# Hybrid trunk: retention and state-space mixers, each followed by an MLP

A Trainium2 kernel in raw Bass, and a series of changes to it. Each change is traced through the code, then its result is given.

SyncE streams weight chunks into a ring of four `w_raw` slots. ScalarE copies each chunk to `w_hi`, VectorE writes the remainder to `w_lo`, and TensorE multiplies both; `raw_full`, `hi_ready`, `lo_ready` and `chunk_done` order this ring, with ScalarE and VectorE running `LEAD` = 3 chunks ahead. Activations reach the channel layout through transposes ("fills") into the four `banks` of PSUM; `bank_full` announces a fill, ScalarE splits off its high part, VectorE its low part, and `consumed` releases the bank. Block results collect in `gemm`, are drained by ScalarE and VectorE under the `drained` semaphores, and return to the residual `h` through post-norm steps on VectorE and GpSimd. The layers are a retention mixer, an MLP, a state-space mixer and a second MLP, after which `h` is stored to `out`.

## The inputs

The reference program's inputs, by name, type and shape:

~~~text
x: float32 [1, 256, 2048]
norm_mix_pre: float32 [2, 2048]
norm_mix_post: float32 [2, 2048]
norm_ffn_pre: float32 [2, 2048]
norm_ffn_post: float32 [2, 2048]
ret_w_in: float32 [1, 2048, 12288]
ret_gn_w: float32 [1, 4096]
ret_w_out: float32 [1, 4096, 2048]
ssd_w_in: float32 [1, 2048, 10304]
ssd_conv_w: float32 [1, 4, 6144]
ssd_conv_b: float32 [1, 6144]
ssd_dt_bias: float32 [1, 64]
ssd_a_log: float32 [1, 64]
ssd_d: float32 [1, 64]
ssd_norm_w: float32 [1, 4096]
ssd_w_out: float32 [1, 4096, 2048]
mlp_w_up: float32 [2, 2048, 8192]
mlp_w_down: float32 [2, 8192, 2048]
~~~

## The kernel

This version passes the check below. Parts that the changes do not touch are left out, as marked.

~~~python
from contextlib import ExitStack
import numpy as np
import concourse.bass as bass
from concourse import mybir
ALU = mybir.AluOpType
ACT = mybir.ActivationFunctionType
AX_X = mybir.AxisListType.X
F32 = mybir.dt.float32
F32R = mybir.dt.float32r
BF16 = mybir.dt.bfloat16
P = 128
SEQ = 256
T = SEQ // P
D = 2048
KT = D // P
NB = 512
CH = 8
CK = KT // CH
RAW = 4
SPLIT = 4
LEAD = 3
NBANK = 4
DECAY_CHUNK = 64
HEADS = 8
DK = 256
DV = 512
PAIRS = HEADS // 2
INNER = 4096
GROUPS = 8
SHEADS = 64
HPG = SHEADS // GROUPS
HD = 64
TAPS = 4
CONV_KT = 48
FF_GROUPS = 4
RMS_EPS = 1e-6
GN_EPS = 1e-5
# ... lines 38 to 41 left out
F_RET = F_ROW0 + 1
F_PHASE1 = F_RET + 12 * PAIRS
F_PHASE2 = F_PHASE1 + 8
F_DT = F_PHASE2 + 8
# ... lines 46 to 48 left out
F_GTAIL = F_G1 + 12 * (GROUPS - 1)
F_PHASE3 = F_GTAIL + 5
F_PHASE = (F_PHASE0, F_PHASE1, F_PHASE2, F_PHASE3)
COL_FFN = 32
COL_PRE = (0, COL_FFN, 16, COL_FFN + 16)
COL_GN = 64
COL_SN = 96
COL_CONV = 128
NCOLS = COL_CONV + (TAPS + 1) * CONV_KT
CONST_LOADS = 6
class Fill:
    def __init__(self, static, turns=0):
        self.bank = static % NBANK
        self.full = turns * NBANK + (static + 1)
        self.turn = turns + static // NBANK
        self.static, self.turns = static, turns
    def __add__(self, n):
        return Fill(self.static + n, self.turns)
def squares_before(k):
    return 8 * k + (2 * GROUPS if k > 4 else 0)
def residual_source(k, b, t, drained, mw_ready):
    if k % 4 == 1:
        return drained[b % 2], 4 * ((B_RET_OUT if k == 1 else B_SSD_OUT) + b // 2) + 2 * (t + 1)
    return mw_ready, 8 * (k // 4) + 2 * b + t + 1
def pool_from(k):
    return 5 if k == 7 else 2
def residual_counts(k, j):
    f = pool_from(k)
    return ((2 + 8) * (k // 2) + j + 1 + min(j + 1, f), (8 - 2) * (k // 2) + max(j + 1 - f, 0))
class Steps:
    def __init__(self):
        self.base, self.n = 0, 0
    def next(self):
        self.n += 1
        return self.base + self.n
    def loop(self, i, per):
        self.start, self.per = self.base + self.n, per
        self.base, self.n = i * per + self.start, 0
    def end(self, times):
        assert self.n == self.per, (self.n, self.per)
        self.base, self.n = self.start + times * self.per, 0
def hybrid_trunk(nc, x, norm_mix_pre, norm_mix_post, norm_ffn_pre, norm_ffn_post, ret_w_in, ret_gn_w,
                 ret_w_out, ssd_w_in, ssd_conv_w, ssd_conv_b, ssd_dt_bias, ssd_a_log, ssd_d, ssd_norm_w,
                 ssd_w_out, mlp_w_up, mlp_w_down, rot_cos, rot_sin, ret_decay, masks, out):
    with ExitStack() as ctx:
        def sb(name, shape, dt=F32):
            return ctx.enter_context(nc.sbuf_tensor(name, shape, dt))
        def sem(name):
            return ctx.enter_context(nc.semaphore(name))
# ... lines 98 to 109 left out
        var = sb("var", [P, 8, T])
        std = sb("std", [P, 8, T])
        rstd = sb("rstd", [P, 8, T])
        inv_ms = sb("inv_ms", [P, 2, T])
        rms_row = sb("rms_row", [P, SEQ])
        bn = sb("bn", [P, 4, 6])
        mv = sb("mv", [P, 4, 2])
        waited = sb("waited", [P, 1])
        head_var = sb("head_var", [P, 4])
        head_std = sb("head_std", [P, 4])
        head_rstd = sb("head_rstd", [P, 4])
        group_ssq = sb("group_ssq", [P, T])
        group_var = sb("group_var", [P, T])
        group_std = sb("group_std", [P, T])
        group_rstd = sb("group_rstd", [P, T])
        junk = sb("junk", [P, T, NB], BF16)
        arena = sb("arena", [P, 13568])
        def part(at, *shape):
            n = int(np.prod(shape))
            v = arena[:, at:at + n]
            if len(shape) == 2:
                v = v.rearrange("p (a b) -> p a b", a=shape[0])
            if len(shape) == 3:
                v = v.rearrange("p (a b c) -> p a b c", a=shape[0], b=shape[1])
            return v
        cos_t = part(0, SEQ)
        sin_t = part(SEQ, SEQ)
        rms_cols0 = part(512, T, P)
        rot_a = part(1024, 2, NB)
# ... lines 139 to 144 left out
        decay = part(9984, 2, 384)
        rows = part(10752, 4, P)
        acc = part(0, T, D)
        mw = part(4096, T, D)
# ... lines 149 to 151 left out
        ct = part(2048, GROUPS, SEQ)
        pre = part(4096, 2, NB)
        conv = part(5120, 4, SEQ)
        yoff = part(5120, NB)
        yy = part(6144, T, NB)
        xdt = part(7168, T, NB)
        xoff = part(8192, NB)
        sz = part(8704, T, NB)
        mm = part(9728, 4, NB)
        cb = part(11776, 3, P)
        bcg = part(12160, 2, SEQ)
        dt_raw = part(12288, KT, SHEADS)
        dt = part(12672, T, SHEADS)
        da = part(12800, T, SHEADS)
        edge = part(12928, 2, SHEADS)
        woff = part(13056, SHEADS)
        d_bc = part(13312, SHEADS)
        a_bc = part(13376, SHEADS)
        dtb_bc = part(13440, SHEADS)
        gcol = part(13504, TAPS + 1, 4)
        dt_t = part(7168, SEQ)
        rms_cols2 = part(7424, T, P)
        dx, de, ds_, ds2, dp = (part(6144 + 128 * i, T, SHEADS) for i in range(5))
        gemm = ctx.enter_context(nc.psum_tensor("gemm", [P, 2, T, NB], F32))
        banks = ctx.enter_context(nc.psum_tensor("banks", [P, NBANK, NB], F32))
# ... lines 177 to 182 left out
        pre_full, mask_full, const_full, cols_full, cols_ready = sem("pre_full"), sem("mask_full"), sem("const_full"), sem("cols_full"), sem("cols_ready")
        rot_full, ssdc_full = sem("rot_full"), sem("ssdc_full")
        decay_full, wpost_full, dtw_full = sem("decay_full"), sem("wpost_full"), sem("dtw_full")
        ut_hi_ready, yt_hi_ready, ht_hi_ready = sem("ut_hi_ready"), sem("yt_hi_ready"), sem("ht_hi_ready")
        h_dve_ready, h_pool_ready, squares_done = sem("h_dve_ready"), sem("h_pool_ready"), sem("squares_done")
        var_ready, std_ready, rstd_ready = sem("var_ready"), sem("std_ready"), sem("rstd_ready")
        dve_step, pool_step = sem("dve_step"), sem("pool_step")
        rot_done, head_var_ready, head_std_ready = sem("rot_done"), sem("head_var_ready"), sem("head_std_ready")
        head_rstd_ready, y_scaled = sem("head_rstd_ready"), sem("y_scaled")
        rms_cols_ready, ht_lo_ready = sem("rms_cols_ready"), sem("ht_lo_ready")
        conv_done = sem("conv_done")
        squared, acc_zero, mw_ready = sem("squared"), sem("acc_zero"), sem("mw_ready")
        dtw_hi_ready, dtw_lo_ready = sem("dtw_hi_ready"), sem("dtw_lo_ready")
        dt_abs, dt_exp, a_exp, da_ready = sem("dt_abs"), sem("dt_exp"), sem("a_exp"), sem("da_ready")
        woff_ready, conv_silu, bcg_ready = sem("woff_ready"), sem("conv_silu"), sem("bcg_ready")
        da_masked, m_done, x_ready, gated = sem("da_masked"), sem("m_done"), sem("x_ready"), sem("gated")
        group_var_ready = sem("group_var_ready")
        group_std_ready, group_rstd_ready = sem("group_std_ready"), sem("group_rstd_ready")
        group_scaled, out_done = sem("group_scaled"), sem("out_done")
        def residual_half(engine, k, j, t):
            ready, n = residual_source(k, j // 2, t, drained, mw_ready)
            engine.wait_ge(ready, n)
            c = slice(SEQ * j, SEQ * (j + 1))
            if engine is nc.gpsimd:
                n = pool_steps.next()
                engine.tensor_tensor(mw[:, t, c], mw[:, t, c], rstd[:, k, t:t + 1].to_broadcast([P, SEQ]), ALU.mult
                                     ).then_inc(pool_step, 1)
                engine.wait_ge(pool_step, n)
                engine.tensor_tensor(h[:, t, c], h[:, t, c], mw[:, t, c], ALU.add).then_inc(h_pool_ready, 1)
            else:
                engine.scalar_tensor_tensor(out=h[:, t, c], in0=mw[:, t, c], scalar=rstd[:, k, t:t + 1], in1=h[:, t, c],
                                            op0=ALU.mult, op1=ALU.add).then_inc(h_dve_ready, 1)
        def wait_h(engine, k, j):
            n_dve, n_pool = residual_counts(k, j)
            engine.wait_ge(h_dve_ready, n_dve)
            if n_pool > 0:
                engine.wait_ge(h_pool_ready, n_pool)
        w_in_v = ret_w_in[0].rearrange("(k p) n -> p k n", p=P)
        w_ro_v = ret_w_out[0].rearrange("(k p) n -> p k n", p=P)
        w_si_v = ssd_w_in[0].rearrange("(k p) n -> p k n", p=P)
        w_so_v = ssd_w_out[0].rearrange("(k p) n -> p k n", p=P)
        w_up_v = [mlp_w_up[i].rearrange("(k p) n -> p k n", p=P) for i in range(2)]
        w_dn_v = [mlp_w_down[i].rearrange("(k p) n -> p k n", p=P) for i in range(2)]
        pool_steps = Steps()
        block = ctx.enter_context(nc.Block())
        @block.sync
        def _(sp):
            def load_unit(u, w, kt0, col):
                for c in range(CH):
                    free = u * CH + (c - RAW + 1)
                    if not isinstance(free, int) or free > 0:
                        sp.wait_ge(lo_ready, free)
                    sp.dma_start(w_raw[:, c % RAW, :, :],
                                 w[:, bass.ds(kt0 + CK * c, CK), bass.ds(col, NB)]
                                 ).then_inc(raw_full[c % RAW], 16)
            def load_pair(p):
                u = p * 6 + U_RET
                load_unit(u, w_in_v, 0, p * 512)
                if not isinstance(p, int):
                    f = Fill(F_RET + 3, (p - 1) * 3)
                    sp.wait_ge(consumed[f.bank], f.turn + 1)
                sp.dma_start(decay, ret_decay[:, bass.ds(p * 768, 768)].rearrange("p (a b) -> p a b", a=2)
                             ).then_inc(decay_full, 16)
                load_unit(u + 1, w_in_v, 0, p * 512 + 2048)
                for i in range(2):
                    load_unit(u + (2 + i), w_in_v, 0, p * 1024 + (4096 + 512 * i))
                for i in range(2):
                    load_unit(u + (4 + i), w_in_v, 0, p * 1024 + (8192 + 512 * i))
            def load_out(u0, w):
                for b in range(4):
                    for half in range(2):
                        load_unit(u0 + 2 * b + half, w, KT * half, NB * b)
            def load_mlp(u0, layer):
                with sp.Fori(0, FF_GROUPS) as g:
                    for j in range(4):
                        load_unit(g * 8 + (u0 + j), w_up_v[layer], 0, g * 2048 + NB * j)
                    for j in range(4):
                        load_unit(g * 8 + (u0 + 4 + j), w_dn_v[layer], g * KT, NB * j)
            sp.dma_start(mask[:, :, :], masks.rearrange("p (a b) -> p a b", a=3)).then_inc(mask_full, 16)
            for i in range(4):
                sp.dma_start(h[:, :, NB * i:NB * (i + 1)],
                             x[0].rearrange("(t p) d -> p t d", p=P)[:, :, NB * i:NB * (i + 1)]
                             ).then_inc(x_full[i], 16)
            load_pair(0)
            with sp.Fori(1, PAIRS) as p:
                load_pair(p)
            load_out(U_RET_OUT, w_ro_v)
            load_mlp(U_MLP0, 0)
            for k, col in enumerate((8192, 8704, 9216, 9728)):
                load_unit(U_SSD + k, w_si_v, 0, col)
            with sp.Fori(1, GROUPS + 1) as g1:
                load_unit(g1 * 2 + (U_SSD + 2), w_si_v, 0, g1 * NB + (INNER - NB))
                load_unit(g1 * 2 + (U_SSD + 3), w_si_v, 0, g1 * NB + (-NB))
            load_out(U_SSD_OUT, w_so_v)
            load_mlp(U_MLP1, 1)
            for i in range(4):
                wait_h(sp, 7, 2 * i + 1)
                sp.dma_start(out[0].rearrange("(t p) d -> p t d", p=P)[:, :, NB * i:NB * (i + 1)],
                             h[:, :, NB * i:NB * (i + 1)]).then_inc(out_done, 16)
            sp.wait_ge(out_done, 64)
        @block.tensor
        def _(pe):
            def chunk(u, c, hi, lo, kt0, par, start, stop):
                pe.wait_ge(lo_ready, u * CH + (c + 1))
                s = c % SPLIT
                for kk in range(CK):
# ... lines 289 to 298 left out
            def chunk_t(u, c, par):
                pe.wait_ge(lo_ready, u * CH + (c + 1))
                s = c % SPLIT
                for kk in range(CK):
# ... lines 303 to 309 left out
                mm_.then_inc(chunk_done, 1)
            def unit(u, par, turn, hi=ut_hi, lo=ut_lo, kt0=0, start=True, stop=True, turned=False, before={}, after_={}):
                if start and (not isinstance(turn, int) or turn > 0):
                    pe.wait_ge(drained[par], turn * 4)
                for c in range(CH):
                    for f in before.get(c, ()):
                        f()
                    if turned:
                        chunk_t(u, c, par)
                    else:
                        chunk(u, c, hi, lo, kt0, par, start, stop)
                    for f in after_.get(c, ()):
                        f()
            def unit_t(u, par, turn, before={}, after_={}):
                unit(u, par, turn, turned=True, before=before, after_=after_)
            def free(f):
                if not isinstance(f.turn, int) or f.turn > 0:
                    pe.wait_ge(consumed[f.bank], f.turn)
            def turn_to_channels(f, src):
                free(f)
                for kk in range(2):
# ... lines 331 to 334 left out
            def norm_fill(phase, j):
                if phase == 0:
                    pe.wait_ge(x_full[j // 2], 16)
                else:
                    wait_h(pe, 2 * phase - 1, j)
                turn_to_channels(Fill(F_PHASE[phase] + j),
                                 lambda t, kk: h[:, t, P * (2 * j + kk):P * (2 * j + kk + 1)])
            def ut_ready(phase, j):
                f = Fill(F_PHASE[phase] + j)
                pe.wait_ge(consumed[f.bank], f.turn + 1)
            def columns(loaded, n_loaded, parts):
                pe.wait_ge(loaded, n_loaded)
                at = 0
                for i, n in enumerate(parts):
                    tr = pe.transpose(gemm[:, 1, 0, at:at + n], rows[0:n, i, :], ident[0:n, 0:n])
                    at += n
                tr.then_inc(cols_full, 1)
            def first_unit(phase, u, turn, more={}):
                for j in range(2):
                    norm_fill(phase, j)
                if phase == 0:
                    columns(pre_full, 16, (COL_FFN,))
                aft = {c: [lambda c=c: norm_fill(phase, c + 3)] for c in range(5)}
                aft[0].insert(0, lambda: norm_fill(phase, 2))
                if phase == 0:
                    aft[2] += [lambda: pe.wait_ge(cols_ready, 1), lambda: columns(const_full, 16 * CONST_LOADS, (128, 96, 96, 48))]
                for c, fs in more.items():
                    aft[c] = aft.get(c, []) + list(fs)
                unit_t(u, 0, turn, before={c: [lambda c=c: ut_ready(phase, c)] for c in range(CH)}, after_=aft)
            def rms_fill(f, n, src):
                pe.wait_ge(rms_cols_ready, n)
                free(f)
                for t in range(T):
                    tr = pe.transpose(banks[:, f.bank, P * t:P * (t + 1)], src[:, t, :], ident)
                tr.then_inc(bank_full, 1)
            def scores(p, f, hh):
# ... lines 371 to 392 left out
            def heads_out(f, p, hh):
                pe.wait_ge(y_scaled, p * 4 + 2 * (hh + 1))
                for j in range(2):
                    turn_to_channels(f + (2 * hh + j),
                                     lambda t, kk: sg[:, hh, t, P * (2 * j + kk):P * (2 * j + kk + 1)])
            def pair_fill(p, idx):
                return Fill(F_RET + idx, p * 3)
# ... lines 400 to 408 left out
            def pair_tail(p):
                return {5: [lambda: heads_out(pair_fill(p, 8), p, 0)], 7: [lambda: heads_out(pair_fill(p, 8), p, 1)]}
            pe.wait_ge(mask_full, 16)
            first_unit(0, U_RET, B_RET)
            pe.wait_ge(cols_ready, 2)
            pair_rest(0)
            with pe.Fori(1, PAIRS) as p:
                unit_t(p * 6 + U_RET, 0, p * 3 + B_RET, after_=pair_tail(p - 1))
                pair_rest(p)
            def yt_wait(f):
                return [lambda: pe.wait_ge(consumed[f.bank], f.turn + 1)]
            def out_projection(u0, b0, tail0, tail1, waits0, waits1):
                for b in range(4):
                    unit(u0 + 2 * b, b % 2, b0 + b // 2, yt_hi, yt_lo, 0, True, False,
                         after_=tail0 if b == 0 else {}, before=waits0 if b == 0 else {})
                    unit(u0 + 2 * b + 1, b % 2, b0 + b // 2, yt_hi, yt_lo, KT, False, True,
                         after_=tail1 if b == 0 else {}, before=waits1 if b == 0 else {})
            out_projection(
                U_RET_OUT, B_RET_OUT, pair_tail(3), {},
                {0: [w for j in range(4) for w in yt_wait(pair_fill(2, 8 + j))]},
                {4 + j: yt_wait(pair_fill(3, 8 + j)) for j in range(4)})
            def mlp(phase, u0, b0):
                def hidden_wait(g, c):
                    pe.wait_ge(ht_lo_ready, (g + (phase // 2) * FF_GROUPS) * 8 + (c + 1))
                def rest(g):
# ... lines 434 to 436 left out
                    unit(u + 4, 0, b + 2, yt_hi, yt_lo,
                         before={c: [lambda c=c: hidden_wait(g, c)] for c in range(CH)})
                    for j in range(1, 4):
                        unit(u + 4 + j, j % 2, b + 2 + j // 2, yt_hi, yt_lo)
# ... lines 441 to 468 left out
            def decay_sums():
                pe.wait_ge(da_ready, 1)
                f = Fill(F_DECAY)
                free(f)
# ... lines 473 to 507 left out
            def group_out(g, f):
                pe.wait_ge(group_scaled, g * 2 + 2)
                for i in range(2):
                    turn_to_channels(f + i, lambda t, kk: yy[:, t, P * (2 * i + kk):P * (2 * i + kk + 1)])
# ... lines 512 to 523 left out
                def gf(idx):
                    return Fill(F_G1 + idx, (g - 1) * 3)
# ... lines 526 to 541 left out
        def _(act):
            def slot(u, c):
                u, c = u + (c + LEAD) // CH, (c + LEAD) % CH
                if isinstance(u, int) and u >= U_END:
                    return
                act.wait_ge(raw_full[c % RAW], (u * 2 + (c // RAW + 1)) * 16)
                freed = u * CH + (c - SPLIT + 1)
                if not isinstance(freed, int) or freed > 0:
                    act.wait_ge(chunk_done, freed)
                act.activation(w_hi[:, c % SPLIT, :, :], w_raw[:, c % RAW, :, :], ACT.Copy
                               ).then_inc(hi_ready, 1)
            def unit(u, at={}):
                for c in range(CH):
                    slot(u, c)
                    for f in at.get(c, ()):
                        f()
            def block_done(u):
                act.wait_ge(chunk_done, u * CH + CH)
            def split_fill(f, dst, k, col, ready):
                act.wait_ge(bank_full, f.full)
                if col is None:
# ... lines 563 to 568 left out
                s_.then_inc(ready, 1)
            def square(src, t, total, n):
                if not isinstance(n, int) or n >= T:
                    act.wait_ge(squares_done, n - (T - 1))
                act.activation(junk[:, t, :], src, ACT.Square, accum_out=total).then_inc(squares_done, 1)
            def norm_hi(phase, j):
                split_fill(Fill(F_PHASE[phase] + j), ut_hi, 2 * j, COL_PRE[phase] + 2 * j, ut_hi_ready)
            def squares(phase, b):
                if phase == 0:
                    act.wait_ge(x_full[b], 16)
                else:
                    wait_h(act, 2 * phase - 1, 2 * b + 1)
                for t in range(T):
                    square(h[:, t, NB * b:NB * (b + 1)], t, ssq[:, 2 * phase, t, b:b + 1],
                           squares_before(2 * phase) + 2 * b + t)
            def root(k):
                act.wait_ge(var_ready, k + 1)
                act.activation(std[:, k, :], var[:, k, :], ACT.Sqrt).then_inc(std_ready, 1)
            def first_unit(phase, u, more={}):
                if phase > 0:
                    root(2 * phase - 1)
                for j in range(2):
                    norm_hi(phase, j)
                at = {c: [lambda c=c: norm_hi(phase, c + 2)] for c in range(6)}
                for b, c in enumerate((1, 3, 4, 5)):
                    at.setdefault(c, []).append(lambda b=b: squares(phase, b))
                at.setdefault(7, []).append(lambda: root(2 * phase))
                for c, fs in more.items():
                    at[c] = list(fs) + at.get(c, [])
                unit(u, at)
            for i, (src, loaded) in enumerate(((norm_mix_pre, pre_full), (norm_ffn_pre, const_full),
                                               (ret_gn_w, const_full), (ssd_norm_w, const_full))):
                act.dma_start(rows[32 * i:32 * (i + 1), 0, :], src.rearrange("l (k c) -> (l k) c", c=P)
                              ).then_inc(loaded, 16)
            taps = ssd_conv_w[0].rearrange("a (k c) -> (a k) c", c=P)
            for i in range(2):
                act.dma_start(rows[0:2 * CONV_KT, 1 + i, :], taps[2 * CONV_KT * i:2 * CONV_KT * (i + 1), :]
                              ).then_inc(const_full, 16)
            act.dma_start(rows[0:CONV_KT, 3, :], ssd_conv_b.rearrange("l (k c) -> (l k) c", c=P)
                          ).then_inc(const_full, 16)
            act.dma_start(cos_t, rot_cos[:, :]).then_inc(rot_full, 16)
            act.dma_start(sin_t, rot_sin[:, :]).then_inc(rot_full, 16)
            for dst, src in ((d_bc, ssd_d), (a_bc, ssd_a_log), (dtb_bc, ssd_dt_bias)):
                act.dma_start(dst, src.to_broadcast([P, SHEADS])
                              ).then_inc(ssdc_full, 16)
            def load_wpost(src, f_or_u):
                act.wait_ge(chunk_done, f_or_u * CH)
                act.dma_start(wpost, src.to_broadcast([P, D])).then_inc(wpost_full, 16)
            for c in range(LEAD):
                slot(-1, CH - LEAD + c)
            act.wait_ge(cols_ready, 1)
            def pair_fill(p, idx):
                return Fill(F_RET + idx, p * 3)
            def evacuate_block(u, par, dst, func, k):
                block_done(u)
                act.wait_ge(rstd_ready, k + 1)
                for t in range(T):
                    act.activation(dst[:, t, :], gemm[:, par, t, :], func, scale=rstd[:, k, t:t + 1]
                                   ).then_inc(drained[par], 2)
            def head_root(p):
                act.wait_ge(head_var_ready, p + 1)
                act.activation(head_std[:, :], head_var[:, :], ACT.Sqrt).then_inc(head_std_ready, 1)
            def heads_hi(p, hh):
                for j in (2 * hh, 2 * hh + 1):
                    split_fill(pair_fill(p, 8 + j), yt_hi, p * 8 + 2 * j, p * 8 + (COL_GN + 2 * j), yt_hi_ready)
            def pair_rest(p):
                u = p * 6 + U_RET
# ... lines 636 to 640 left out
            def pair_tail(p):
                return {0: [lambda: evacuate_block(p * 6 + (U_RET + 5), 1, sg[:, 1], ACT.Silu, 0)],
                        2: [lambda: head_root(p)], 6: [lambda: heads_hi(p, 0)]}
# ... lines 644 to 649 left out
            def square_block(u, par, k, b):
                block_done(u)
                for t in range(T):
                    square(gemm[:, par, t, :], t, ssq[:, k, t, b:b + 1], squares_before(k) + 2 * b + t)
# ... lines 654 to 663 left out
            def mlp(phase, u0, post):
                def hidden(g, j):
                    block_done(g * 8 + (u0 + j))
                    for i in range(2):
                        act.activation(zt[:, j % 2, i, :], gemm[:, j % 2, i, :], ACT.Relu).then_inc(drained[j % 2], 2)
                def hidden_hi(g, j):
                    for i in range(2):
                        act.wait_ge(squared, (g + (phase // 2) * FF_GROUPS) * 8 + (2 * j + i + 1))
                        act.activation(yt_hi[:, 4 * j + 2 * i:4 * j + 2 * i + 2, :].rearrange("p a b -> p (a b)"),
                                       zt[:, j % 2, i, :], ACT.Copy).then_inc(ht_hi_ready, 1)
                def rest(g, last):
                    u = g * 8 + u0
# ... lines 676 to 691 left out
                if phase == 1:
                    act.dma_start(dt_raw, w_si_v[:, :, 10240:10304]).then_inc(dtw_full, 16)
                rest(FF_GROUPS - 1, True)
                square_acc(3)
            mlp(1, U_MLP0, norm_ffn_post[0:1, :])
            def dt_hi():
                act.wait_ge(dtw_full, 16)
                act.activation(yt_hi[:, 28:32, :].rearrange("p a b -> p (a b)"),
                               dt_raw.rearrange("p a b -> p (a b)"), ACT.Copy).then_inc(dtw_hi_ready, 1)
            def exp_abs():
                act.wait_ge(dt_abs, 1)
                act.activation(de, de, ACT.Exp, scale=-1.0).then_inc(dt_exp, 1)
            def exp_a():
                act.wait_ge(ssdc_full, 48)
                act.activation(a_bc, a_bc, ACT.Exp).then_inc(a_exp, 1)
            def exp_edges():
                f = Fill(F_DECAY)
                act.wait_ge(bank_full, f.full)
                act.activation(edge, banks[:, f.bank, 0:2 * SHEADS].rearrange("p (a b) -> p a b", a=2), ACT.Exp
                               ).then_inc(consumed[f.bank], 1)
            def dt_out():
                f = Fill(F_DT)
                act.wait_ge(bank_full, f.full)
                act.activation(dt_t[0:SHEADS, :], banks[0:SHEADS, f.bank, 0:SEQ], ACT.Copy).then_inc(consumed[f.bank], 1)
            def conv_out(n, i, dst):
                act.wait_ge(conv_done, n + (i + 1))
                act.activation(dst, conv[:, 2 * i:2 * i + 2, :], ACT.Silu).then_inc(conv_silu, 1)
            def exp_seg(f, i):
                g = f + i
                act.wait_ge(bank_full, g.full)
                act.activation(mm[:, i, :], banks[:, g.bank, :], ACT.Exp).then_inc(consumed[g.bank], 1)
            def group_square(g):
                act.wait_ge(gated, g * 2 + 2)
                for t in range(T):
                    square(yy[:, t, :], t, group_ssq[:, t:t + 1], g * 2 + (40 + t))
            def group_root(g):
                act.wait_ge(group_var_ready, g + 1)
                act.activation(group_std[:, :], group_var[:, :], ACT.Sqrt).then_inc(group_std_ready, 1)
            def group_hi(g, f):
                for i in range(2):
                    split_fill(f + i, yt_hi, g * 4 + 2 * i, g * 4 + (COL_SN + 2 * i), yt_hi_ready)
            def bc_silu(k, c0=3):
                dst = (bt, ct)[k // 2]
                return {c0 + 2 * i: [lambda i=i: conv_out(2 * k, i, dst[:, 4 * (k % 2) + 2 * i:4 * (k % 2) + 2 * i + 2, :])]
                        for i in range(2)}
            def merged(*ats):
                out_ = {}
                for at in ats:
                    for c, fs in at.items():
                        out_.setdefault(c, []).extend(fs)
                return out_
            first_unit(2, U_SSD, {0: [dt_hi]})
            dt_out()
            unit(U_SSD + 1, merged({2: [exp_a, exp_abs]}, bc_silu(0, 5)))
            exp_edges()
            unit(U_SSD + 2, bc_silu(1))
            unit(U_SSD + 3, bc_silu(2))
            unit(U_SSD + 4, merged(bc_silu(3), {
                5: [lambda: exp_seg(Fill(F_G0 + 1), 0)], 6: [lambda: exp_seg(Fill(F_G0 + 1), 1)],
                7: [lambda: exp_seg(Fill(F_G0 + 1), 2)]}))
            def x_silu(g):
                return {3 + 2 * i: [lambda i=i: conv_out(g * 2 + 8, i, conv[:, 2 * i:2 * i + 2, :])] for i in range(2)}
            unit(U_SSD + 5, merged({0: [lambda: exp_seg(Fill(F_G0 + 1), 3)]}, x_silu(0)))
            with act.Fori(1, GROUPS) as g:
                def gf(idx):
                    return Fill(F_G1 + idx, (g - 1) * 3)
# ... lines 758 to 771 left out
        def _(dve):
            steps = Steps()
            def slot(u, c):
                u, c = u + (c + LEAD) // CH, (c + LEAD) % CH
                if isinstance(u, int) and u >= U_END:
                    return
                dve.wait_ge(hi_ready, u * CH + (c + 1))
                dve.tensor_tensor(w_lo[:, c % SPLIT, :, :], w_raw[:, c % RAW, :, :],
                                  w_hi[:, c % SPLIT, :, :].bitcast(F32), ALU.subtract).then_inc(lo_ready, 1)
            def unit(u, at={}):
                for c in range(CH):
                    slot(u, c)
                    for f in at.get(c, ()):
                        f()
            def block_done(u):
                dve.wait_ge(chunk_done, u * CH + CH)
            def split_fill(f, hi, lo, k, col, ready, n):
                dve.wait_ge(ready, n)
                if col is None:
# ... lines 791 to 799 left out
                s_.then_inc(consumed[f.bank], 1)
            def norm_lo(phase, j):
                split_fill(Fill(F_PHASE[phase] + j), ut_hi, ut_lo, 2 * j, COL_PRE[phase] + 2 * j,
                           ut_hi_ready, 8 * phase + j + 1)
# ... lines 804 to 809 left out
            def inverse(k):
                dve.wait_ge(std_ready, k + 1)
                dve.reciprocal(rstd[:, k, :], std[:, k, :]).then_inc(rstd_ready, 1)
            def pre_norm(phase):
                dve.wait_ge(squares_done, squares_before(2 * phase) + 8)
                mean_square(2 * phase)
                inverse(2 * phase)
                if phase % 2 == 1:
                    dve.wait_ge(rstd_ready, 2 * phase + 1)
                    n = steps.next()
                    r = rstd[:, 2 * phase, :]
                    dve.tensor_tensor(inv_ms[:, phase // 2, :], r, r, ALU.mult).then_inc(dve_step, 1)
                    dve.wait_ge(dve_step, n)
            def residual(k, j):
                if j == 0:
                    dve.wait_ge(rstd_ready, k + 1)
                for t in range(2 if j < pool_from(k) else 1):
                    residual_half(dve, k, j, t)
            def post_norm(k):
                dve.wait_ge(squares_done, squares_before(k) + 8)
                mean_square(k)
                inverse(k)
            def first_unit(phase, u, more={}, late=()):
                at = {c: [lambda c=c: norm_lo(phase, c + 2)] for c in range(6)}
                if phase > 0:
                    k = 2 * phase - 1
                    post_norm(k)
                    residual(k, 0)
                    residual(k, 1)
                    norm_lo(phase, 0)
                    residual(k, 2)
                    residual(k, 3)
                    norm_lo(phase, 1)
                    at[0] += [lambda: residual(k, 4), lambda: residual(k, 5)] + list(late)
                    at[1] += [lambda: residual(k, 6), lambda: residual(k, 7)]
                else:
                    norm_lo(phase, 0)
                    norm_lo(phase, 1)
                    at[4].append(lambda: copy_columns(1, COL_FFN, NCOLS))
                at.setdefault(7, []).append(lambda: pre_norm(phase))
                for c, fs in more.items():
                    at[c] = list(fs) + at.get(c, [])
                unit(u, at)
            def copy_columns(n, a, b):
                dve.wait_ge(cols_full, n + 1)
                dve.tensor_copy(cols[:, a:b], gemm[:, 1, 0, a:b]).then_inc(cols_ready, 1)
                dve.wait_ge(cols_ready, n + 1)
            for c in range(LEAD):
                slot(-1, CH - LEAD + c)
            copy_columns(0, 0, COL_FFN)
            def pair_fill(p, idx):
                return Fill(F_RET + idx, p * 3)
            def spread_rms(k, dst):
                dve.wait_ge(rstd_ready, k + 1)
                dve.tensor_copy(dst, rstd[:, k, :].unsqueeze(2).to_broadcast([P, T, P])).then_inc(rms_cols_ready, 1)
            def scale_tables():
                dve.wait_ge(rot_full, 32)
                f = Fill(F_ROW0)
                dve.wait_ge(bank_full, f.full)
                n = steps.next()
                dve.tensor_tensor(cos_t, cos_t, banks[:, f.bank, 0:SEQ], ALU.mult).then_inc(dve_step, 1)
                dve.tensor_tensor(sin_t, sin_t, banks[:, f.bank, 0:SEQ], ALU.mult).then_inc(consumed[f.bank], 1)
                dve.wait_ge(dve_step, n)
                dve.wait_ge(consumed[f.bank], f.turn + 1)
# ... lines 874 to 911 left out
            def head_variance(p):
                dve.tensor_scalar(head_var[:, :], mv[:, :, 1], GN_EPS, None, ALU.add).then_inc(head_var_ready, 1)
            def head_inverse(p):
                dve.wait_ge(head_std_ready, p + 1)
                dve.reciprocal(head_rstd[:, :], head_std[:, :]).then_inc(head_rstd_ready, 1)
            def heads_lo(p, hh):
                for j in (2 * hh, 2 * hh + 1):
                    split_fill(pair_fill(p, 8 + j), yt_hi, yt_lo, p * 8 + 2 * j, p * 8 + (COL_GN + 2 * j),
                               yt_hi_ready, p * 4 + (j + 1))
# ... lines 921 to 930 left out
            def pair_tail(p):
                return {0: [lambda: head_variance(p)], 1: [lambda: head_gate(p, 1)], 3: [lambda: head_inverse(p)],
                        6: [lambda: heads_lo(p, 0)]}
# ... lines 934 to 941 left out
            def weigh_tile(par, b, n, t):
                dve.wait_ge(squares_done, squares_before(1 if n == 1 else 5) + 2 * b + t + 1)
                dve.tensor_tensor(mw[:, t, NB * b:NB * (b + 1)], gemm[:, par, t, :],
                                  wpost[:, NB * b:NB * (b + 1)], ALU.mult).then_inc(drained[par], 2)
# ... lines 946 to 991 left out
            def chained(make):
                n = steps.next()
                make().then_inc(dve_step, 1)
                dve.wait_ge(dve_step, n)
            def dt_input():
                f = Fill(F_DT_BACK)
                dve.wait_ge(bank_full, f.full)
                dve.wait_ge(rstd_ready, 5)
                dve.wait_ge(ssdc_full, 48)
                for t in range(T):
                    s_ = dve.scalar_tensor_tensor(out=dx[:, t, :], in0=banks[:, f.bank, SHEADS * t:SHEADS * (t + 1)],
# ... lines 1003 to 1007 left out
            def dt_chain():
# ... lines 1009 to 1023 left out
                for t in range(T):
                    s_ = dve.scalar_tensor_tensor(out=da[:, t, :], in0=dt[:, t, :], scalar=-1.0, in1=a_bc,
                                                  op0=ALU.mult, op1=ALU.mult)
                s_.then_inc(da_ready, 1)
            def edge_weights():
                f = Fill(F_DECAY)
                dve.wait_ge(consumed[f.bank], f.turn + 1)
                dve.tensor_tensor(woff, edge[:, 0, :], dt[:, 0, :], ALU.mult).then_inc(woff_ready, 1)
            def conv_columns(k):
                chained(lambda: dve.tensor_copy(
                    gcol, cols[:, COL_CONV:NCOLS].rearrange("p (a k) -> p a k", k=CONV_KT)[:, :, bass.ds(k, 4)]))
# ... lines 1035 to 1100 left out
            def group_variance(g):
                dve.wait_ge(squares_done, g * 2 + 42)
                dve.tensor_scalar(group_var[:, :], group_ssq[:, :], 1.0 / NB, RMS_EPS, ALU.mult, ALU.add
                                  ).then_inc(group_var_ready, 1)
            def group_inverse(g):
                dve.wait_ge(group_std_ready, g + 1)
                dve.reciprocal(group_rstd[:, :], group_std[:, :]).then_inc(group_rstd_ready, 1)
            def group_lo(g, f):
                for i in range(2):
                    split_fill(f + i, yt_hi, yt_lo, g * 4 + 2 * i, g * 4 + (COL_SN + 2 * i),
                               yt_hi_ready, g * 2 + (16 + i + 1))
            def conv_unit(u, par, turn, k, n, c0=0, first=()):
                return {c0: list(first) + [lambda: before_conv(u, par, turn), lambda: conv_columns(k)],
                        c0 + 1: [lambda: convolve(0, n)], c0 + 3: [lambda: convolve(1, n)]}
            def bc_conv(k, c0=0, first=()):
                return conv_unit(U_SSD + k, k % 2, B_SSD + k // 2, 32 + 4 * k, 2 * k, c0, first)
            def x_conv(g):
                return conv_unit(g * 2 + (U_SSD + 4), 0, g + (B_SSD + 2), g * 4, g * 2 + 8)
            def merged(*ats):
                out_ = {}
                for at in ats:
                    for c, fs in at.items():
                        out_.setdefault(c, []).extend(fs)
                return out_
# ... lines 1125 to 1137 left out
                def gf(idx):
                    return Fill(F_G1 + idx, (g - 1) * 3)
# ... lines 1140 to 1159 left out
        def _(pool):
# ... lines 1161 to 1169 left out
            def heads_scale(p):
                pool.wait_ge(head_rstd_ready, p + 1)
                for i in range(4):
# ... lines 1173 to 1177 left out
                    y = sg[:, i // 2, i % 2, :]
                    pool.tensor_tensor(y, y, head_rstd[:, i:i + 1].to_broadcast([P, NB]), ALU.mult).then_inc(y_scaled, 1)
            with pool.Fori(0, PAIRS) as p:
                rotate_add(p, 0)
                rotate_add(p, 1)
                heads_scale(p)
            def residual(k):
                pool.wait_ge(rstd_ready, k + 1)
                for j in range(pool_from(k), 8):
                    residual_half(pool, k, j, 1)
# ... lines 1188 to 1204 left out
            def copy_bc(g):
                pool.tensor_copy(bcg[:, 0, :], bt[:, g, :])
                pool.tensor_copy(bcg[:, 1, :], ct[:, g, :]).then_inc(bcg_ready, 1)
# ... lines 1208 to 1215 left out
                def per_head(v):
                    return v.rearrange("p (a b) -> p a b", a=HPG)
                def head_row(v):
                    return v[:, bass.ds(g * HPG, HPG)].unsqueeze(2).to_broadcast([P, HPG, HD])
# ... lines 1220 to 1238 left out
            def group_scale(g):
                pool.wait_ge(group_rstd_ready, g + 1)
                for t in range(T):
                    pool.tensor_tensor(yy[:, t, :], yy[:, t, :], group_rstd[:, t:t + 1].to_broadcast([P, NB]),
                                       ALU.mult).then_inc(group_scaled, 1)
            pool.wait_ge(da_ready, 1)
            pool.wait_ge(woff_ready, 1)
            mask_da(0)
# ... lines 1247 to 1250 left out
                def gf(idx):
                    return Fill(F_G1 + idx, (g - 1) * 3)
# ... lines 1253 to 1265 left out
_INS = ["x", "norm_mix_pre", "norm_mix_post", "norm_ffn_pre", "norm_ffn_post", "ret_w_in", "ret_gn_w", "ret_w_out",
        "ssd_w_in", "ssd_conv_w", "ssd_conv_b", "ssd_dt_bias", "ssd_a_log", "ssd_d", "ssd_norm_w", "ssd_w_out",
        "mlp_w_up", "mlp_w_down"]
_OUTS = [((1, SEQ, D), "float32")]
# ... lines 1270 to 1288 left out
def kernel(**inputs):
# ... lines 1290 to 1296 left out
    for name, a in named:
        arrays[f"in_{name}_dram"] = a
        args.append(nc.dram_tensor(f"in_{name}_dram", a.shape, _mybir.dt.from_np(a.dtype), kind="ExternalInput").ap())
    for i, (shape, dtype) in enumerate(_OUTS):
        dt = _mybir.dt.from_np(_np.dtype(dtype))
        args.append(nc.dram_tensor(f"out_{i}_dram", shape, dt, kind="ExternalOutput").ap())
# ... lines 1303 to 1307 left out
~~~

## The check

Each version is built for the chip and then run in the instruction-level simulator with its race detector on. The run must end, and the outputs must be finite and agree with the reference within bounds. A version can fail by a data race (a PSUM bank conflict among them), a semaphore race, a deadlock, NaN or inf, wrong values, a read of memory that it has not written, or a refusal by the build. The simulator fills memory that was never written with NaN and refuses most reads of bytes that still belong to an earlier tile.

## Change 1, to the kernel above

~~~diff
--- before.py
+++ after.py
@@ -227,17 +227,23 @@
         block = ctx.enter_context(nc.Block())
         @block.sync
         def _(sp):
-            def load_unit(u, w, kt0, col):
+            def load_unit(u, w, kt0, col, before={}):
                 for c in range(CH):
+                    if c in before:
+                        before[c]()
                     free = u * CH + (c - RAW + 1)
                     if not isinstance(free, int) or free > 0:
                         sp.wait_ge(lo_ready, free)
                     sp.dma_start(w_raw[:, c % RAW, :, :],
                                  w[:, bass.ds(kt0 + CK * c, CK), bass.ds(col, NB)]
                                  ).then_inc(raw_full[c % RAW], 16)
+            def load_x(i):
+                sp.dma_start(h[:, :, NB * i:NB * (i + 1)],
+                             x[0].rearrange("(t p) d -> p t d", p=P)[:, :, NB * i:NB * (i + 1)]
+                             ).then_inc(x_full[i], 16)
             def load_pair(p):
                 u = p * 6 + U_RET
-                load_unit(u, w_in_v, 0, p * 512)
+                load_unit(u, w_in_v, 0, p * 512, before={i: lambda i=i: load_x(i) for i in range(4)} if isinstance(p, int) else {})
                 if not isinstance(p, int):
                     f = Fill(F_RET + 3, (p - 1) * 3)
                     sp.wait_ge(consumed[f.bank], f.turn + 1)
@@ -259,10 +265,6 @@
                     for j in range(4):
                         load_unit(g * 8 + (u0 + 4 + j), w_dn_v[layer], g * KT, NB * j)
             sp.dma_start(mask[:, :, :], masks.rearrange("p (a b) -> p a b", a=3)).then_inc(mask_full, 16)
-            for i in range(4):
-                sp.dma_start(h[:, :, NB * i:NB * (i + 1)],
-                             x[0].rearrange("(t p) d -> p t d", p=P)[:, :, NB * i:NB * (i + 1)]
-                             ).then_inc(x_full[i], 16)
             load_pair(0)
             with sp.Fori(1, PAIRS) as p:
                 load_pair(p)
@@ -587,8 +589,8 @@
             def first_unit(phase, u, more={}):
                 if phase > 0:
                     root(2 * phase - 1)
-                for j in range(2):
-                    norm_hi(phase, j)
+                    norm_hi(phase, 0)
+                    norm_hi(phase, 1)
                 at = {c: [lambda c=c: norm_hi(phase, c + 2)] for c in range(6)}
                 for b, c in enumerate((1, 3, 4, 5)):
                     at.setdefault(c, []).append(lambda b=b: squares(phase, b))
@@ -596,27 +598,32 @@
                 for c, fs in more.items():
                     at[c] = list(fs) + at.get(c, [])
                 unit(u, at)
-            for i, (src, loaded) in enumerate(((norm_mix_pre, pre_full), (norm_ffn_pre, const_full),
-                                               (ret_gn_w, const_full), (ssd_norm_w, const_full))):
-                act.dma_start(rows[32 * i:32 * (i + 1), 0, :], src.rearrange("l (k c) -> (l k) c", c=P)
-                              ).then_inc(loaded, 16)
-            taps = ssd_conv_w[0].rearrange("a (k c) -> (a k) c", c=P)
-            for i in range(2):
-                act.dma_start(rows[0:2 * CONV_KT, 1 + i, :], taps[2 * CONV_KT * i:2 * CONV_KT * (i + 1), :]
+            act.dma_start(rows[0:32, 0, :], norm_mix_pre.rearrange("l (k c) -> (l k) c", c=P)).then_inc(pre_full, 16)
+            def load_vectors():
+                for i, src in enumerate((norm_ffn_pre, ret_gn_w, ssd_norm_w)):
+                    act.dma_start(rows[32 * (i + 1):32 * (i + 2), 0, :], src.rearrange("l (k c) -> (l k) c", c=P)
+                                  ).then_inc(const_full, 16)
+                taps = ssd_conv_w[0].rearrange("a (k c) -> (a k) c", c=P)
+                for i in range(2):
+                    act.dma_start(rows[0:2 * CONV_KT, 1 + i, :], taps[2 * CONV_KT * i:2 * CONV_KT * (i + 1), :]
+                                  ).then_inc(const_full, 16)
+                act.dma_start(rows[0:CONV_KT, 3, :], ssd_conv_b.rearrange("l (k c) -> (l k) c", c=P)
                               ).then_inc(const_full, 16)
-            act.dma_start(rows[0:CONV_KT, 3, :], ssd_conv_b.rearrange("l (k c) -> (l k) c", c=P)
-                          ).then_inc(const_full, 16)
-            act.dma_start(cos_t, rot_cos[:, :]).then_inc(rot_full, 16)
-            act.dma_start(sin_t, rot_sin[:, :]).then_inc(rot_full, 16)
-            for dst, src in ((d_bc, ssd_d), (a_bc, ssd_a_log), (dtb_bc, ssd_dt_bias)):
-                act.dma_start(dst, src.to_broadcast([P, SHEADS])
-                              ).then_inc(ssdc_full, 16)
+                act.dma_start(cos_t, rot_cos[:, :]).then_inc(rot_full, 16)
+                act.dma_start(sin_t, rot_sin[:, :]).then_inc(rot_full, 16)
+                for dst, src in ((d_bc, ssd_d), (a_bc, ssd_a_log), (dtb_bc, ssd_dt_bias)):
+                    act.dma_start(dst, src.to_broadcast([P, SHEADS])
+                                  ).then_inc(ssdc_full, 16)
             def load_wpost(src, f_or_u):
                 act.wait_ge(chunk_done, f_or_u * CH)
                 act.dma_start(wpost, src.to_broadcast([P, D])).then_inc(wpost_full, 16)
-            for c in range(LEAD):
-                slot(-1, CH - LEAD + c)
+            slot(-1, CH - 3)
             act.wait_ge(cols_ready, 1)
+            norm_hi(0, 0)
+            slot(-1, CH - 2)
+            norm_hi(0, 1)
+            slot(-1, CH - 1)
+            load_vectors()
             def pair_fill(p, idx):
                 return Fill(F_RET + idx, p * 3)
             def evacuate_block(u, par, dst, func, k):
@@ -843,9 +850,7 @@
                     at[0] += [lambda: residual(k, 4), lambda: residual(k, 5)] + list(late)
                     at[1] += [lambda: residual(k, 6), lambda: residual(k, 7)]
                 else:
-                    norm_lo(phase, 0)
-                    norm_lo(phase, 1)
-                    at[4].append(lambda: copy_columns(1, COL_FFN, NCOLS))
+                    at[6] = [lambda: copy_columns(1, COL_FFN, NCOLS)]
                 at.setdefault(7, []).append(lambda: pre_norm(phase))
                 for c, fs in more.items():
                     at[c] = list(fs) + at.get(c, [])
@@ -854,9 +859,12 @@
                 dve.wait_ge(cols_full, n + 1)
                 dve.tensor_copy(cols[:, a:b], gemm[:, 1, 0, a:b]).then_inc(cols_ready, 1)
                 dve.wait_ge(cols_ready, n + 1)
-            for c in range(LEAD):
-                slot(-1, CH - LEAD + c)
             copy_columns(0, 0, COL_FFN)
+            slot(-1, CH - 3)
+            norm_lo(0, 0)
+            slot(-1, CH - 2)
+            norm_lo(0, 1)
+            slot(-1, CH - 1)
             def pair_fill(p, idx):
                 return Fill(F_RET + idx, p * 3)
             def spread_rms(k, dst):
~~~

The change interleaves the `x` loads with the first weight chunks, issues the constant loads later through `load_vectors`, and alternates the first splits of weights and `h` on ScalarE and VectorE. Two things are to be checked: whether ScalarE reaches `load_vectors` without needing TensorE work behind the `const_full` wait, and whether every `load_x` is issued ahead of any `lo_ready` wait that depends on it.

After the `pre_full` load ScalarE runs `slot(-1, CH - 3)`, waits for `cols_ready` at 1, then alternates `norm_hi(0, 0)` and `norm_hi(0, 1)` with the other two lead slots and calls `load_vectors()`. The lead slots are chunks 0 to 2 of unit 0, with `freed` from -3 to -1, so they need only `raw_full`. `cols_ready` comes from `copy_columns(0, 0, COL_FFN)`, VectorE's first step, fed by TensorE's first `columns`. That call and fills 0 and 1 precede TensorE's unit. The `const_full` wait is in `aft[2]`, so the six loads reach 96 without it.

In `load_unit`, `before[c]()` stands ahead of the wait, and `free` is `c - 3`, which is at most 0 for c = 0 to 3. All four `load_x` calls are issued before the first `lo_ready` wait, at c = 4.

Each phase 0 fill is still split once: 0 and 1 in the leads, 2 to 7 in `at[0]` to `at[5]`. TensorE first asks for `cols_ready` at 2 after the unit, so the copy in `at[6]` serves it.

Verdict: it passes the check.

Result: the version passed the check.

## Change 2, on top of change 1

~~~diff
--- before.py
+++ after.py
@@ -359,7 +359,7 @@
                 aft = {c: [lambda c=c: norm_fill(phase, c + 3)] for c in range(5)}
                 aft[0].insert(0, lambda: norm_fill(phase, 2))
                 if phase == 0:
-                    aft[2] += [lambda: pe.wait_ge(cols_ready, 1), lambda: columns(const_full, 16 * CONST_LOADS, (128, 96, 96, 48))]
+                    aft[5] = [lambda: pe.wait_ge(cols_ready, 1), lambda: columns(const_full, 16 * CONST_LOADS, (128, 96, 96, 48))]
                 for c, fs in more.items():
                     aft[c] = aft.get(c, []) + list(fs)
                 unit_t(u, 0, turn, before={c: [lambda c=c: ut_ready(phase, c)] for c in range(CH)}, after_=aft)
~~~

The change moves TensorE's second `columns` call in the first unit, with its `cols_ready` and `const_full` waits, from after chunk 2 to after chunk 5. Two things are to be checked: whether TensorE can reach that call without work that VectorE does after `copy_columns(1, COL_FFN, NCOLS)`, and whether `gemm[:, 1, 0, :]` is copied to `cols` before a later unit overwrites it.

The comprehension gives `aft` keys 0 to 4, so `aft[5]` is a new entry and no `norm_fill` is lost. Chunk 5 needs `lo_ready` at 6, from VectorE's `slot` at step 2, and `ut_ready(0, 5)`, from `norm_lo(0, 5)` in `at[3]`. The call then needs `cols_ready` at 1, given in VectorE's lead, and `const_full` at 96, from the six DMAs of `load_vectors()`. VectorE's copy is in `at[6]`, behind the slot for chunk 1 of unit 1; through ScalarE that slot needs `chunk_done` at 8 + 1 - 4 + 1 = 6, which chunk 5 completes before the call. Chunks 6 and 7 use `at[4]` and `at[5]`, so TensorE needs nothing behind the copy.

The call writes 128 + 96 + 96 + 48 = 368 columns of `gemm[:, 1, 0, :]`, while this unit uses `par` 0. The Trainium skill's TensorE page says matmuls complete in program order, so the last transpose's increment covers all four. The copy raises `cols_ready` to 2, and `pe.wait_ge(cols_ready, 2)` stands before `pair_rest(0)`, so the columns are copied before another unit writes there.

Verdict: it passes the check.

Result: the version passed the check.

## Change 3, to the kernel above

~~~diff
--- before.py
+++ after.py
@@ -843,9 +843,7 @@
                     at[0] += [lambda: residual(k, 4), lambda: residual(k, 5)] + list(late)
                     at[1] += [lambda: residual(k, 6), lambda: residual(k, 7)]
                 else:
-                    norm_lo(phase, 0)
-                    norm_lo(phase, 1)
-                    at[4].append(lambda: copy_columns(1, COL_FFN, NCOLS))
+                    at[6] = [lambda: copy_columns(1, COL_FFN, NCOLS)]
                 at.setdefault(7, []).append(lambda: pre_norm(phase))
                 for c, fs in more.items():
                     at[c] = list(fs) + at.get(c, [])
~~~

The change removes the phase 0 calls `norm_lo(phase, 0)` and `norm_lo(phase, 1)` from VectorE's `first_unit` and moves the second column copy from `at[4]` to `at[6]`. Two things are to be checked: whether `copy_columns(1, COL_FFN, NCOLS)` can run before TensorE needs `cols_ready` at 2, and whether fills 0 and 1 get their `ut_lo` writes and the `consumed` increments that `ut_ready` awaits.

TensorE asks for `cols_ready` at 2 in `pe.wait_ge(cols_ready, 2)`, after `first_unit`. The second `columns` call stands in `aft[2]`, and chunks 6 and 7 take their low parts from `at[4]` and `at[5]`, ahead of `at[6]`. The later copy is in a legal position.

`split_fill` on VectorE ends in `s_.then_inc(consumed[f.bank], 1)`, and `norm_lo` is its caller for this phase. With the two calls deleted, `at[0]` to `at[5]` cover fills 2 to 7, and VectorE's lead holds only three `slot` calls and `copy_columns(0, 0, COL_FFN)`. Fills 0 and 1 get no low split and no release.

TensorE runs `ut_ready(0, 0)` before chunk 0 and waits for fill 0's `consumed` count. Fill 2 is in `aft[0]`, behind that chunk, so `bank_full` stays at 2. ScalarE waits in `norm_hi(0, 2)` for 3, leaving `ut_hi_ready` at 2, and VectorE waits in `norm_lo(0, 2)` for 3. All three stand. The unwritten `ut_lo` parts are a second fault, never reached because the wait precedes chunk 0.

Verdict: it deadlocks.

Result: the version deadlocked.

~~~text
DeadlockException: Deadlock detected!
simulate(): machine quiescent with 21 timeline(s) still parked — deadlock:
  core 0 I-13084: parked on SemWait { wait: SyncWait { sync_type: semaphore, id: 109, ant_name: Some("bank_full"), wait_mode: sem_ge_imm, wait_value: Some(3), wait_reg: None }, receive_overhead_ns: 8 }
  core 0 I-13085: parked on DeviceAcquire { device: Engine { engine: Activation, component: WAIT_STAGE }, role: OTHER, parts: DeviceParts { mask: 65535, mode: 0 } }
  core 0 I-13087: parked on DeviceAcquire { device: Engine { engine: Activation, component: WAIT_STAGE }, role: OTHER, parts: DeviceParts { mask: 65535, mode: 0 } }
  core 0 I-16303: parked on SemWait { wait: SyncWait { sync_type: semaphore, id: 128, ant_name: Some("ut_hi_ready"), wait_mode: sem_ge_imm, wait_value: Some(3), wait_reg: None }, receive_overhead_ns: 7 }
[cut]
~~~
